# A change to a kernel

A Trainium2 kernel in Tile. Each change is traced through the code before it is run; then its result is given, and at the end why.

## The inputs

From the reference program:

~~~python
D_MODEL = 1024
BATCH = 1
SEQ = 256
DEPTH = 2
N_MIXERS = 2
N_A_LAYERS = (DEPTH + 1) // 2
N_B_LAYERS = DEPTH // 2
D_FF = ((8 * D_MODEL // 3 + 127) // 128) * 128
CHUNK = 128
A_DIM = 2 * D_MODEL
A_HEADS = 8
A_HEAD_DIM = A_DIM // A_HEADS
POOL_WINDOWS = (2, 4, 8, 16)
B_GROUPS = len(POOL_WINDOWS)
B_DIM = D_MODEL
B_GROUP_DIM = B_DIM // B_GROUPS
EPS = 1e-6
_first_inputs = first_inputs
_narrow_inputs = first_inputs
DEPTH_2 = 1
MLA_HEADS = 8
MLA_Q_RANK = 256
MLA_KV_RANK = 128
MLA_NOPE = 64
MLA_ROPE = 32
MLA_V = 64
ROPE_THETA = 10000.0
DSA_HEADS = 8
DSA_KV_HEADS = 2
DSA_HEAD_DIM = 64
IDX_HEADS = 8
IDX_DIM = 32
IDX_TOPK_MAX = 256
N_EXPERTS = 32
TOP_K = 4
D_EXPERT = D_MODEL
SWIGLU_ALPHA = 1.702
SWIGLU_LIMIT = 7.0
NORM_EPS = 1e-6
NEG_INF = -1e30
Q_BLOCK = 128
MOE_BLOCK = 128
MIX_WIDTH = MLA_HEADS * MLA_V + DSA_HEADS * DSA_HEAD_DIM
IN_WIDTH = sum(IN_SPLITS)
DEPTH_3 = 1
CHUNK_3 = 64
SB_HEAD_DIM = 64
SB_HEADS = D_MODEL // 128
SSM_WIDTH = D_MODEL // 2
def setup_inputs(seed=0):
    out = dict(first_inputs(seed))
    for name, value in second_inputs(seed + 1).items():
        if name != "x":
            out[name + "_2"] = value
    for name, value in third_inputs(seed + 2).items():
        if name != "x":
            out[name + "_3"] = value
    return out
def setup_inputs(seed=0):
    import zlib
    import numpy as np
    out = dict(_drawn_inputs(seed))
    spreads = {}
    factors = {'b_ada_2': 7.181,
     'g_pre_mix_2': 8.0,
     'g_post_mix_2': 8.0,
     'g_pre_ffn_2': 8.0,
     'g_post_ffn_2': 24.262,
     'g_q_a_2': 8.0,
     'g_kv_a_2': 8.0,
     'w_q_b_2': 4.879,
     'b_router_2': 8.0,
     'b_mlp1_2': 27.789,
     'b_mlp2_2': 64.0,
     'norm_mix_pre_3': 2.737,
     'norm_mix_post_3': 3.339,
     'b_gate_3': 26.876,
     'ssm_a_re_3': 64.0,
     'ssm_a_im_3': 44.136,
     'ssm_log_dt_3': 53.48,
     'ssm_b_re_3': 64.0,
     'ssm_b_im_3': 64.0,
     'ssm_c_re_3': 64.0,
     'ssm_c_im_3': 63.392,
     'ssm_b_glu_3': 39.221,
     'norm_xa_pre_3': 3.504,
     'norm_xa_post_3': 3.411,
     'norm_ffn_post_3': 3.904,
     'ffn_conv_b_3': 8.0}
    for name, (base, spread) in spreads.items():
        noise = np.random.default_rng([zlib.crc32(name.encode()), seed]).standard_normal(out[name].shape)
        drawn = base * np.exp(spread * noise) if base else spread * noise
        out[name] = jnp.asarray(drawn.astype(out[name].dtype))
    for name, factor in factors.items():
        out[name] = (out[name] * factor).astype(out[name].dtype)
    return out
~~~

## The kernel

This version passes the check below. Parts that the changes do not touch are left out, as marked.

~~~python
import itertools
import math
from contextlib import ExitStack, contextmanager
import numpy as np
import concourse.bass as bass
import concourse.tile as tile
from concourse import mybir
from concourse.masks import make_identity
from concourse._compat import with_exitstack
F32 = mybir.dt.float32
F32R = mybir.dt.float32r
I32 = mybir.dt.int32
# ... lines 13 to 15 left out
P = 128
T = 256
D = 1024
KT = D // P
# ... lines 20 to 33 left out
class Net:
    def __init__(self, ctx, tc, I):
        self.ctx, self.tc, self.nc, self.I = ctx, tc, tc.nc, I
        self.uid = 0
        pool = lambda name, bufs, **kw: ctx.enter_context(tc.tile_pool(name=name, bufs=bufs, **kw))
        self.const = pool("const", 1)
# ... lines 40 to 45 left out
        self.ident = self.const.tile([P, P], F32, name="ident")
# ... lines 47 to 56 left out
    def rings(self, split, right=0, left=0):
# ... lines 58 to 60 left out
        if self.ring_size != split:
# ... lines 62 to 65 left out
            if split:
                self.splitp = self.ring_scope.enter_context(self.tc.tile_pool(name=self.nm("splitp"), bufs=split, reuse_waits="tile"))
# ... lines 68 to 72 left out
    def nm(self, s):
        self.uid += 1
        return f"{s}_{self.uid}"
    def bank(self):
        return self.psum.tile([P, 512], F32, tag="b", name=self.nm("b"))
# ... lines 78 to 93 left out
        at = 0
# ... lines 95 to 113 left out
        xin = self.rawp.tile([P, 2, D], F32, tag="raw", name=self.nm("xin"))
# ... lines 115 to 126 left out
            ot = self.rawp.tile([P, 2, 512], F32, tag="raw", name=self.nm("ot"))
# ... lines 128 to 136 left out
    def split(self, hi, lo, src):
        a = self.nc.scalar.copy(hi, src)
        return a.ins, self.nc.vector.tensor_tensor(lo, src, hi.bitcast(F32), op=ALU.subtract).ins
# ... lines 140 to 148 left out
        mm = self.nc.tensor.matmul
        mm(out, whi, xhi, start=start, stop=False, skip_group_check=True)
        mm(out, whi, xlo, start=False, stop=False, skip_group_check=True)
        mm(out, wlo, xhi, start=False, stop=stop, skip_group_check=True)
# ... lines 153 to 172 left out
    def add_up(self, acc, tail, update, nxt, pool, fill=()):
# ... lines 174 to 206 left out
        ps = self.bank()
# ... lines 208 to 218 left out
        ps = self.bank()[:, :T]
# ... lines 220 to 237 left out
    def slot(self, dtype=F32):
        return self.rawp.tile([P, 2048], dtype, tag="raw", name=self.nm("raw"))
    def raw(self, src, k, n, load=True):
# ... lines 241 to 244 left out
    def unit(self, src, slot=False):
# ... lines 246 to 248 left out
    def parts(self, a, b, slot=False):
# ... lines 250 to 265 left out
        per = 2048 // (k * P)
# ... lines 267 to 320 left out
    def ffn(self, w_in, w_out, nxt, side, pieces=False, ready=(), fill=()):
# ... lines 322 to 324 left out
        with self.tc.tile_pool(name=self.nm("ffna"), bufs=3) as ap_:
# ... lines 326 to 364 left out
            A = {}
# ... lines 366 to 413 left out
    def sgu(self, w_in, w_s, b_s, w_out, vg, nxt):
        nc = self.nc
        A2 = 2048
        with self.tc.tile_pool(name=self.nm("sgu1"), bufs=1) as p1, \
                self.tc.tile_pool(name=self.nm("sgu3"), bufs=3) as p3:
# ... lines 419 to 429 left out
            nc.gpsimd.affine_select(wsT, wsT, pattern=[[0, 8], [1, P]], compare_op=ALU.is_ge, fill=0.0,
                                    base=0, channel_multiplier=-1)
# ... lines 432 to 463 left out
            WO = {}
# ... lines 465 to 496 left out
    def pool_mixer(self, w_in, w_grp, scale, w_out, nxt):
        nc = self.nc
        Z = 16
        with self.tc.tile_pool(name=self.nm("pm1"), bufs=1) as p1, \
                self.tc.tile_pool(name=self.nm("pm3"), bufs=3) as p3:
# ... lines 502 to 512 left out
            WO = {}
# ... lines 514 to 570 left out
    def ada_jobs(self, c, w, b, mod):
        nc = self.nc
        sc = self.const.tile([P, KT], F32, name=self.nm("sc"))
        sel = self.const.tile([P, 1], F32, name=self.nm("sel"))
# ... lines 575 to 579 left out
        def job(i):
            ps = self.bank()
            for q in range(2):
                raw = self.raw(w[512 * q:512 * (q + 1), 512 * i:512 * (i + 1)], 4, 512)
# ... lines 584 to 590 left out
        def turned():
            i, row = rows.pop()
            pt = self.bank()
            for z in range(4):
                nc.tensor.matmul(pt[:, z:z + 1], row[:, z * P:(z + 1) * P], sel, start=z == 0, stop=True, skip_group_check=True)
            nc.vector.tensor_tensor(mod[:, 4 * i:4 * i + 4], pt[:, 0:4], b()[:, 4 * i:4 * i + 4], op=ALU.add)
# ... lines 597 to 605 left out
    def places_job(self, scratch, pos):
        nc = self.nc
        self.places = scratch.tile([P, 4, T], F32, name=self.nm("places"))
# ... lines 609 to 638 left out
        ps = self.bank()
# ... lines 640 to 650 left out
    def softmax(self, pool, ps, scale, scales=None):
# ... lines 652 to 655 left out
        at = [sum(y.shape[1] for y in ps[:i]) for i in range(c + 1)]
# ... lines 657 to 670 left out
    def attn_turn(self, pool, pq, causal=True):
        nc = self.nc
        pt = self.bank()
# ... lines 674 to 679 left out
        nc.scalar.copy(pT[:, 0:2 * P], pt[:, 0:2 * P])
        o = 3 * P if causal else 2 * P
        nc.vector.tensor_copy(pT[:, o:], pt[:, o:])
# ... lines 683 to 687 left out
    def gain(self, pool, sc, g):
        ga = pool.tile([P, KT], F32, name=self.nm("ga"))
        self.nc.vector.scalar_tensor_tensor(ga, sc, 1.0, g, op0=ALU.add, op1=ALU.mult)
        return ga
    def route_begin(self, scratch):
        self.w_route = self.const.tile([P, KT, 32], F32, name=self.nm("w_route"))
# ... lines 694 to 699 stand in the diff
        both = self.small.tile([P, 2, KT], F32, tag="both", name=self.nm("both"), bufs=1)
        nc.vector.scalar_tensor_tensor(both[:, 0, :], sc, 1.0, V["g_pre_ffn"], op0=ALU.add, op1=ALU.mult)
        nc.vector.tensor_copy(both[:, 1, :], sh)
        slot = self.slot()
        t, row = slot[:, :T].rearrange("p (k e) -> p k e", k=KT), slot[:, T:2 * T]
        nc.gpsimd.dma_start(t, w.rearrange("(k p) n -> p k n", p=P))
        nc.gpsimd.dma_start(row[0:1, 0:32], b.rearrange("(o n) -> o n", o=1))
        nc.vector.memset(row[0:1, 32:32 + P], 1.0)
        ps = self.bank()
        mm(ps[:, 0:32], row[0:1, 32:32 + P], row[0:1, 0:32], start=True, stop=False, skip_group_check=True)
        for k in range(KT):
            mm(ps[:, 0:32], both[:, 1, k:k + 1].to_broadcast([P, P]), t[:, k, :], start=False, stop=k == KT - 1, skip_group_check=True)
        nc.scalar.copy(self.b_route, ps[:, 0:32])
        nc.vector.tensor_tensor(self.w_route, t, both[:, 0, :].unsqueeze(2).to_broadcast([P, KT, 32]), op=ALU.mult)
        nc.tensor.transpose(ps[:2 * KT, P:2 * P], both.rearrange("p z k -> p (z k)"), self.ident)
# ... lines 715 to 717 left out
    def attn2(self, V, mod, w_in, w_q_b, w_kv_b, w_o, nxt, mem):
        nc = self.nc
        mm = nc.tensor.matmul
        col = lambda i: mod[:, 8 * i:8 * i + 8]
        BIG = 2.0 ** 100
        outer = ExitStack()
        p1 = outer.enter_context(self.tc.tile_pool(name=self.nm("at1"), bufs=1))
        with self.tc.tile_pool(name=self.nm("at2"), bufs=2) as p2:
# ... lines 726 to 767 left out
            four = lambda: self.slot().rearrange("p (j t) -> p j t", j=KT)
# ... lines 769 to 828 left out
            top = []
# ... lines 830 to 891 left out
            scored, turned = {}, {}
            def scores(i):
# ... lines 894 to 918 left out
                order = [(z, qt) for z in range(2) for qt in range(2)]
                scored[i] = dict(zip(order, self.softmax(p2, [sc[k] for k in order], 96 ** -0.5 if i < 4 else 0.125, [rqk[:, qt:qt + 1] for _, qt in order] if i < 4 else None)))
            def turn(i):
                pq = scored.pop(i)
# ... lines 923 to 960 left out
            WO = {}
# ... lines 962 to 982 left out
        with self.tc.tile_pool(name=self.nm("at4"), bufs=2) as p4, self.tc.tile_pool(name=self.nm("at3"), bufs=2) as p3:
# ... lines 984 to 993 left out
    def post_norm(self, pool, acc, tail, g, gate=None, nxt=None, fills=((), (), ()), room=None):
# ... lines 995 to 1001 left out
        room = pool.tile([P, KT, T], F32, tag="pn", name=self.nm("pn"), bufs=1) if room is None else room
# ... lines 1003 to 1015 left out
        def scale(p):
# ... lines 1017 to 1047 left out
        if nxt is not None:
            nxt.begin()
        for p in range(KT // 2):
            for z in [slice(0, 1), slice(1, 2)] if p == 0 else [slice(0, 2)]:
                x, y = self.xT[:, 2 * p:2 * p + 2, :][:, z, :], part[p][:, z, :]
                with self.behind(done):
                    self.normed = nc.vector.tensor_tensor(y, y, rb.unsqueeze(1).to_broadcast([P, z.stop - z.start, T]), op=ALU.mult).ins
                late = p % 2 and (p == 1 or nxt is not None)
                i = (nc.gpsimd if late else nc.vector).tensor_tensor(x, x, y, op=ALU.add)
                if not late:
                    done = [i.ins]
            if nxt is not None:
                nxt.parts(p, pool)
                if p == 0 and self.begun:
# ... lines 1062 to 1071 stand in the diff
        top, p0, p6 = (pool(name, side="right") for name in ("mot", "mo0", "mo6"))
        p3, pb = pool("mo3", 4), pool("mob")
        own = lambda: p3.tile([P, 2048], F32, tag="wb", name=self.nm("wb"))
        places = itertools.cycle([self.slot] * 7 + [own] * 4 + [self.slot] * 3)
        place = lambda: next(places)()
        def load(src, n, t):
            t = t.rearrange("p (k n) -> p k n", n=n)
            nc.sync.dma_start(t, src)
            return t
        chosen_rows = lambda: px.tile([P, KT, T], F32, tag="xe", name=self.nm("xe")).rearrange("p k n -> p (k n)")
        def weights(a, b, other={}, late=False):
            a = a.rearrange("(p k) n -> p k n", k=KT)
            b = b.rearrange("(p k) n -> p k n", k=KT)
            if late:
                room = [self.slot() for _ in range(4)]
                return lambda u: load(a[:, u:u + 1, :], 2048, room[u % 4]), lambda u: load(b[:, 2 * u:2 * u + 2, :], D, room[u])
            wa = {u: load(a[:, u:u + 1, :], 2048, place()) for u in range(KT) if u not in other}
            wb = [load(b[:, 2 * u:2 * u + 2, :], D, place()) for u in range(4)]
            wa.update((u, load(a[:, u:u + 1, :], 2048, t())) for u, t in other.items())
            return wa, wb
        with self.tc.high_priority():
            before = top.tile([P, P], F32, name=self.nm("before"))
            allone = top.tile([P, P], F32, name=self.nm("allone"))
            nc.gpsimd.memset(before, 1.0)
# ... lines 1096 to 1108 stand in the diff
            p5 = first_pools.enter_context(tc.tile_pool(name=self.nm("mo5"), bufs=1, reuse_waits="tile"))
# ... lines 1110 to 1117 stand in the diff
            if mem:
                mem.whole(p6, 0)
            ssq = self.small.tile([P, 2], F32, tag="memss", name=self.nm("ssq"))
            with self.behind(early):
                nc.vector.tensor_reduce(ssq, router.ssq, axis=mybir.AxisListType.X, op=ALU.add)
            r2 = self.rstd_tok(ssq, D)
            with self.behind([self.powered]):
                crow = p0.tile([E, N], F32, name=self.nm("crow"))
                skip = p0.tile([P, N], F32, name=self.nm("skip"))
                nc.gpsimd.memset(skip, 0.0)
                c = 0
                for i, r in enumerate(order):
                    if r < FULL:
                        nc.gpsimd.memset(crow[:, c:c + 2], float(r))
                        nc.gpsimd.memset(skip[:, c + 1:c + 2], float(S))
                        c += 2
                    elif i == 0 or order[i - 1] < FULL:
                        n = 1
                        while i + n < len(order) and order[i + n] >= FULL:
                            n += 1
                        nc.gpsimd.iota(crow[:, c:c + n], pattern=[[1, n]], base=r, channel_multiplier=0, allow_small_or_imprecise_dtypes=True)
                        c += n
                drow = self.index(p0, [E, E], [[-1, E]], E - 1, 0)
                dcol = self.index(p0, [E, 1], [[0, 1]], E - 1, -1)
# ... lines 1142 to 1147 stand in the diff
            gate = p0.tile([P, 2, E], F32, name=self.nm("gate"))
            nms = []
            for h in range(2):
                m8 = p0.tile([P, 8], F32, name=self.nm("m8"))
                nc.vector.max(m8, lg[:, h, :E])
                nm_ = p0.tile([P, 2], F32, name=self.nm("nmx"))
# ... lines 1154 to 1157 left out
                rep = p0.tile([P, 40], F32, name=self.nm("rep"))
# ... lines 1159 to 1163 left out
        turned = [(h, slice(32 * i, 32 * i + 32), router.turned[i][:, h * T:(h + 1) * T].rearrange("p (a k) -> p k a", k=KT))
# ... lines 1165 to 1185 left out
        key = p0.tile([E, E], F32, name=self.nm("key"))
        dia = p0.tile([E, E], F32, name=self.nm("dia"))
        rank = p0.tile([E, 2], F32, name=self.nm("rank"))
# ... lines 1189 to 1193 left out
        perm = p0.tile([E, N], F32, name=self.nm("perm"))
# ... lines 1195 to 1199 left out
        slot = p0.tile([P, 2, E], F32, name=self.nm("slot"))
# ... lines 1201 to 1216 left out
        def chosen(out, rows, k):
# ... lines 1218 to 1222 left out
        xe0 = pb.tile([P, KT, S], F32, name=self.nm("xe0"))
        for some in range(0, KT, 4):
# ... lines 1225 to 1231 left out
            for k in range(4):
                chosen(xe0[:, some + k, :], ps[k // 2][:, k % 2, :], some + k)
# ... lines 1234 to 1236 left out
        with self.tc.tile_pool(name=self.nm("mo1"), bufs=1, reuse_waits="tile") as p1, \
                self.tc.tile_pool(name=self.nm("mo2"), bufs=2, reuse_waits="tile") as p2:
            def dispatch(oh, n):
                xe = chosen_rows().rearrange("p (k n) -> p k n", k=KT)[:, :, :n]
                for k in range(0, KT, 2):
                    ps = self.bank()
                    for z in range(2):
                        o = ps[:, z * n:(z + 1) * n]
                        for i, (t, h) in enumerate(((thi, 0), (thi, 1), (tlo, 0), (tlo, 1))):
                            mm(o, t[:, h, k + z, :], oh[:, h, :], start=z == 0 and i == 0, stop=i == 3, skip_group_check=True)
# ... lines 1247 to 1259 stand in the diff
                    if j in hooks:
                        hooks[j]()
                    if callable(wa) and q == 0:
                        w = wa(k)
                    elif not callable(wa):
                        w = wa[k]
                    for b in range(2):
                        mm(pq[q][64 * b:64 * b + 64, :], xe(k), chunk(w[:, 0, :], 2 * q + b), start=False,
# ... lines 1268 to 1283 stand in the diff
                for q in range(2):
                    av = a[:, q, :].rearrange("p (n z) -> p n z", z=2)
                    for i in range(2):
                        nc.tensor.transpose(pt[:, (2 * q + i) * P:(2 * q + i + 1) * P], av[:, :, i], self.ident)
                    nc.vector.tensor_copy(aT[:, q].rearrange("p z b s -> p (z b s)"), pt[:, q * T:(q + 1) * T])
                return aT
            def outer(aT, wb, y, z):
                py = self.bank()
                for k in range(KT):
                    q, b, i = k // 4, k // 2 % 2, k % 2
                    if i == 0:
                        w = wb(k // 2) if callable(wb) else wb[k // 2]
                    for c in range(2):
                        mm(py[64 * c:64 * c + 64, :], aT[:, q, i, b, :], w[:, k % 2, 512 * c:512 * c + 512], start=k == 0,
                           stop=k == KT - 1, tile_position=(0, 64 * c), skip_group_check=True)
                for c in range(2):
                    nc.scalar.copy(y[64 * z:64 * z + 64, 512 * c:512 * c + 512], py[64 * c:64 * c + 64, :])
# ... lines 1301 to 1318 left out
            gp, sp, ps = (self.bank() for _ in range(3))
            both = p2.tile([P, 2, 2, 2, S], F32, tag="aT", name=self.nm("both")).rearrange("p q z b s -> p q (z b s)")[:E]
            gate_r = p1.tile([P, 2, N], F32, name=self.nm("gate_r"))
            slot_r = p1.tile([P, 2, N], F32, name=self.nm("slot_r"))
            def turn():
                for h in range(2):
                    nc.tensor.transpose(gp[:E, h * P:(h + 1) * P], gate[:, h, :], self.ident)
                    nc.tensor.transpose(sp[:E, h * P:(h + 1) * P], slot[:, h, :], self.ident)
                nc.vector.tensor_copy(both[:, 0, :], gp[:E, :T])
                nc.vector.tensor_copy(both[:, 1, :], sp[:E, :T])
            def arrange():
                for z in range(2):
                    for h in range(2):
                        mm(ps[:, (2 * z + h) * N:(2 * z + h + 1) * N], both[:, z, h * P:(h + 1) * P], perm, start=z == 0 and h == 0,
# ... lines 1333 to 1339 stand in the diff
                b2s = self.slot()[:E, :D]
                nc.sync.dma_start(b2s, b2)
                gp = self.bank()
                gT = p2.tile([P, 2, 2, 2, S], F32, tag="aT", name=self.nm("gT")).rearrange("p q z b s -> p (q z b s)")[:E, :T]
                for h in range(2):
                    nc.tensor.transpose(gp[:E, h * P:(h + 1) * P], gate[:, h, :], self.ident)
                nc.vector.tensor_copy(gT, gp[:E, :T])
                for n in range(KT):
                    mm(self.acc_view(acc, n), b2s[:, n * P:(n + 1) * P], gT, start=False, stop=False, skip_group_check=True)
            got, opened = {}, {}
# ... lines 1350 to 1358 stand in the diff
            def first(c, wa):
# ... lines 1360 to 1366 stand in the diff
                    _, oh, i = got.pop(c)
                if z == 0:
                    opened[0] = rows()
                    n = min(2, N - c)
                    if c >= 0:
                        opened[1] = back(([oh[:, h, i:i + n].bitcast(F32) for h in range(2)], [gate_r[:, h, c:c + n] for h in range(2)]))
# ... lines 1373 to 1396 stand in the diff
                nc.vector.tensor_tensor_scan(ends, allone[:, :E], more, 0.0, op0=ALU.mult, op1=ALU.add)
                nc.vector.tensor_tensor(t, ends, more, op=ALU.subtract)
                nc.vector.tensor_scalar(t, t, float(S), 1.0, op0=ALU.mult, op1=ALU.add)
                nc.vector.tensor_tensor(t, t, base, op=ALU.subtract)
                key = p1.tile([P, 2, E], F32, name=self.nm("key"))
                for h in range(2):
                    nc.vector.tensor_tensor(key[:, h, :], slot[:, h, :], base, op=ALU.is_ge)
                    u = p2.tile([P, E], F32, tag="u", name=self.nm("u"))
                    nc.vector.tensor_tensor(u, slot[:, h, :], t, op=ALU.add)
                    nc.vector.tensor_tensor(key[:, h, :], key[:, h, :], u, op=ALU.mult)
                rest = p1.tile([1, 1], I32, name=self.nm("rest"))
                nc.vector.tensor_copy(rest, ends[0:1, E - 1:E])
# ... lines 1409 to 1415 stand in the diff
                wa, wb = weights(w1[bass.ds(e, 1)].rearrange("o a n -> (o a) n"), w2[bass.ds(e, 1)].rearrange("o a n -> (o a) n"))
                mine = [c, c + 1] if r < FULL else [c]
                c += len(mine)
                late = [n for n in range(3) if mem and r == VALUES + 2 * n]
                for n in late:
                    mem.fetch("v", n)
                acts = [first(i, wa) for i in mine]
# ... lines 1423 to 1438 stand in the diff
                nc.vector.tensor_scalar(u, ends, at[:, 0:1], None, op0=ALU.is_le)
                nc.vector.tensor_reduce(who[:, 0:1], u, axis=mybir.AxisListType.X, op=ALU.add)
# ... lines 1441 to 1448 stand in the diff
                    u = p2.tile([P, E], F32, tag="u", name=self.nm("u"))
                    v = p2.tile([P, E], F32, tag="v", name=self.nm("v"))
                    nc.vector.tensor_scalar(u, key[:, h, :], at[:, 1:2], None, op0=ALU.subtract)
                    nc.vector.tensor_scalar(v, u, 1.0, None, op0=ALU.is_ge)
                    nc.vector.scalar_tensor_tensor(v, u, float(S), v, op0=ALU.is_le, op1=ALU.mult)
                    nc.vector.tensor_tensor(u, u, v, op=ALU.mult)
                    nc.vector.tensor_reduce(gcol[:, 2 + h:3 + h], u, axis=mybir.AxisListType.X, op=ALU.add)
                    nc.vector.tensor_tensor(u, gate[:, h, :], v, op=ALU.mult)
                    nc.vector.tensor_reduce(gcol[:, h:h + 1], u, axis=mybir.AxisListType.X, op=ALU.add)
                    nc.vector.tensor_scalar(u[:, 0:1], gcol[:, 2 + h:3 + h], 1.0, None, op0=ALU.subtract)
                    nc.vector.tensor_scalar(oh[:, h, :], iot, u[:, 0:1], None, op0=ALU.is_equal)
# ... lines 1460 to 1466 stand in the diff
        outer_pools.close()
        self.rings(4)
        with self.tc.tile_pool(name=self.nm("mo4"), bufs=2) as p4, self.in_order():
            fills = [lambda: ahead.append(units())] if units else [], [], []
            if mem:
# ... lines 1472 to 1474 left out
            self.post_norm(p4, acc, [], V["g_post_ffn"], col(5), nxt, fills)
    def index(self, pool, shape, pattern, base, ch):
        t = pool.tile(shape, F32, name=self.nm("index"))
        self.nc.gpsimd.iota(t, pattern=pattern, base=base, channel_multiplier=ch, allow_small_or_imprecise_dtypes=True)
        return t
# ... lines 1480 to 1499 left out
    def ssm_jobs(self, scratch, a_re, a_im, log_dt, b_re, b_im, c_re, c_im):
# ... lines 1501 to 1508 left out
        S = {}
        def load():
            slot = self.slot()
            at = 0
# ... lines 1513 to 1533 left out
        def factors():
            decay = self.decay
            with self.tc.tile_pool(name=self.nm("ssp"), bufs=1) as p1:
# ... lines 1537 to 1596 left out
        def turned(i):
            ps = self.bank()
            for k in range(4):
                nc.tensor.transpose(ps[:, k * P:(k + 1) * P], S["blk"][:, 4 * k:4 * k + 4].rearrange("p r a c -> p (r a c)"), self.ident)
            nc.vector.tensor_copy(bT(i).rearrange("p k m -> p (k m)"), ps)
        def outof(i):
# ... lines 1603 to 1605 left out
            for a in range(2):
                for k in range(4):
                    nc.tensor.matmul(ps[64 * a:64 * a + 64, k * P:(k + 1) * P], cn[:, k, :], self.ident, start=k == 0, stop=True,
                                     tile_position=(0, 64 * a), skip_group_check=True)
# ... lines 1610 to 1626 left out
        def turn(b, i):
# ... lines 1628 to 1651 left out
        mm, tt, gt = nc.tensor.matmul, nc.vector.tensor_tensor, nc.gpsimd.tensor_tensor
# ... lines 1653 to 1677 left out
    def mix3(self, V, w_in, w_glu, w_a, w_s, w_out, nxt, units, ahead):
        nc = self.nc
        mm = nc.tensor.matmul
        BIG = 2.0 ** 100
        xhi, xlo = lambda k: self.xhi[:, k, :], lambda k: self.xlo[:, k, :]
        with self.tc.tile_pool(name=self.nm("mx1"), bufs=1, reuse_waits="tile") as p1, \
                self.tc.tile_pool(name=self.nm("mx4"), bufs=2, reuse_waits="tile") as pg:
# ... lines 1685 to 1688 left out
            with self.tc.tile_pool(name=self.nm("mx2"), bufs=1, reuse_waits="tile") as q1, \
                    self.tc.tile_pool(name=self.nm("mx3"), bufs=2, reuse_waits="tile") as q2:
# ... lines 1691 to 1699 left out
                def turn(i):
# ... lines 1701 to 1727 left out
                W = T + P
                parts = {}
# ... lines 1730 to 1757 left out
                def begin(i):
# ... lines 1759 to 1771 left out
                    for z in range(2):
# ... lines 1773 to 1775 left out
                        for o in (0, T):
                            nc.gpsimd.affine_select(e[:, o:o + P], e[:, o:o + P], pattern=[[1, P]], compare_op=ALU.is_gt, fill=0.0,
                                                    base=0, channel_multiplier=-1)
# ... lines 1779 to 1862 left out
            with self.tc.tile_pool(name=self.nm("mx5"), bufs=2) as p2:
# ... lines 1864 to 1909 left out
    def cross(self, V, wq, wo, nxt, units, ahead):
        nc = self.nc
        mm = nc.tensor.matmul
        with self.tc.tile_pool(name=self.nm("xa1"), bufs=1, side="right", reuse_waits="tile") as p1, \
                self.tc.tile_pool(name=self.nm("xa2"), bufs=2) as p2:
# ... lines 1915 to 1930 left out
            def turn(h):
# ... lines 1932 to 1955 left out
            S, U, V_, O = scores, turn, values, out
# ... lines 1957 to 1968 left out
    def conv_ffn(self, V, w_up, w_down, nxt, units):
# ... lines 1970 to 1974 left out
        with self.tc.tile_pool(name=self.nm("cv"), bufs=3) as ap_:
            raw, W, WO, gu, A = {}, {}, {}, {}, {}
# ... lines 1977 to 2055 left out
            self.post_norm(ap_, acc, [(WO[i], A[i]) for i in range(F - TAIL, F)], V["norm_ffn_post"], None, nxt,
                           room=self.slot().rearrange("p (k t) -> p k t", k=KT))
class Memory:
    def __init__(self, net, scratch, mem, g, wk, wv):
        self.net, self.mem, self.g, self.wk, self.wv = net, mem, g, wk, wv
        net.mk = scratch.tile([P, KT, T], F32, name=net.nm("mk"))
        net.mv = scratch.tile([P, 2, D], F32, name=net.nm("mv"))
        self.raws, self.units, self.late, self.m2f = {}, {}, None, []
    def start(self):
        net, nc, g = self.net, self.net.nc, self.g
# ... lines 2066 to 2093 left out
    def split(self, i):
        if i not in self.units:
            self.units[i] = self.net.unit(self.fetch("k", i // 2)[:, :, i % 2 * P:(i % 2 + 1) * P])
        return self.units[i]
    def key(self, i, a=0, b=KT):
        net, m2 = self.net, self.m2
# ... lines 2100 to 2118 left out
        return self.net.nc.vector.tensor_tensor(lo, src, hi.bitcast(F32), op=ALU.subtract).ins
# ... lines 2120 to 2124 left out
        net = self.net
# ... lines 2126 to 2137 left out
class Norm:
    lag = 1
    def __init__(self, net, g):
        self.net, self.g = net, g
    def begin(self):
        self.net.norm_begin()
    def parts(self, p, pool):
# ... lines 2145 to 2153 left out
        net = self.net
# ... lines 2155 to 2158 left out
        net.ssq = net.bank()
    def feed(self, p, pool):
        net = self.net
# ... lines 2162 to 2167 left out
class Router(Norm):
    def __init__(self, net):
        self.net = net
    def begin(self):
        net = self.net
        self.logits = net.bank()[:, 0:64].rearrange("p (h e) -> p h e", h=2)
        self.ssq = net.small.tile([P, 2, 4], F32, tag="ssq", name=net.nm("ssq"), bufs=1)
        self.turned = []
    def parts(self, p, pool):
        net, nc = self.net, self.net.nc
# ... lines 2178 to 2185 left out
        net, nc = self.net, self.net.nc
# ... lines 2187 to 2189 left out
class Nothing(Norm):
# ... lines 2191 to 2194 left out
    def parts(self, p, pool):
        pass
    square = parts
def model(ctx, tc, I, out, stages=None):
    net = Net(ctx, tc, I)
    nc = net.nc
    on = lambda s: stages is None or s in stages
    order = ["f00", "sgu", "f01", "f10", "pool", "f11", "ada", "attn", "moe", "mix3", "xa", "conv"]
# ... lines 2203 to 2219 left out
    V = {}
    if has("f00"):
        V = net.load_vecs(groups[:1], nc.sync)
# ... lines 2223 to 2225 left out
    def vectors():
        V.update(net.load_vecs(groups, nc.sync))
        V["mix3"], V["xa"], V["conv"] = (V.get(k) for k in ("norm_mix_pre", "norm_xa_pre", "norm_ffn_pre"))
    if not has("f00"):
        vectors()
    if has("ada"):
        mod = net.const.tile([P, 48], F32, name="mod")
        todo.remove("ada")
    def norm_of(s):
        if s == "attn":
            return Twice(net, lambda: V["fin"])
        if s == "moe":
            return route
        return Norm(net, lambda: V[s]) if s else Nothing()
    scratch = ctx.enter_context(tc.tile_pool(name="scratch", bufs=1, space=bass.MemoryType.DRAM))
    if has("moe"):
        net.route_begin(scratch)
# ... lines 2243 to 2248 stand in the diff
        with tc.tile_pool(name="first", bufs=2) as pool:
            if type(n) is Norm:
                with tc.high_priority():
                    for p in range(KT // 2):
                        n.parts(p, pool)
                for p in range(KT // 2):
# ... lines 2255 to 2258 left out
    if todo[0] != "moe":
        feed(todo[0])
    ada = net.ada_jobs(lambda: V["c"], I["w_ada_2"][0], lambda: V["b_ada"], mod) if "ada" in stages_on else [lambda: None] * 13
    ssm, mem = [lambda: None] * 15, None
# ... lines 2263 to 2265 left out
        mem = Memory(net, scratch, I["mem_3"][0], lambda: V["norm_mem"], I["xa_wk_3"][0], I["xa_wv_3"][0])
    places = net.places_job(scratch, I["positions_2"][0]) if has("attn") else lambda: None
# ... lines 2268 to 2270 left out
    turn = ssm[7:]
# ... lines 2272 to 2275 left out
    if not has("f00"):
        with tc.tile_pool(name="turn", bufs=2) as net.turnp:
# ... lines 2278 to 2282 left out
                mem.new = lambda: net.turnp.tile([P, 2, T], F32, tag="mem", name=net.nm("mem"))
# ... lines 2284 to 2292 left out
    ahead = []
    for i, s in enumerate(todo):
        after = todo[i + 1] if i + 1 < len(todo) else None
        nxt = norm_of(after)
        units, ahead = (ahead[0] if ahead else ()), []
# ... lines 2298 to 2308 left out
        if s in ("f00", "f01", "f10", "f11"):
            a, b = int(s[1]), int(s[2])
            net.turnp = scope.enter_context(tc.tile_pool(name=f"turn{a}", bufs=2)) if a else None
            ready, fill = [], []
            if s == "f11" and mem:
                mem.new = lambda: net.turnp.tile([P, 2, 2, T], F32, tag="both", name=net.nm("mk"))[:, 0]
                ready = [lambda i=i: mem.split(i) for i in range(2)]
                fill = [lambda i=i: mem.key(i) for i in range(2)]
            net.ffn(I["ffn_w_in"][a, b], I["ffn_w_out"][a, b], nxt, side[s], pieces=i == 0, ready=ready, fill=fill)
        elif s == "sgu":
            net.sgu(I["a_w_in"][0], I["a_w_s"][0], I["a_b_s"][0], I["a_w_out"][0], V["vg"], nxt)
        elif s == "pool":
# ... lines 2321 to 2327 stand in the diff
        elif s == "xa":
            k = lambda n: I[n + "_3"][0]
            net.cross(V, k("xa_wq"), k("xa_wo"), nxt, units, ahead)
        elif s == "conv":
            net.conv_ffn(V, I["ffn_w_up_3"][0], I["ffn_w_down_3"][0], nxt, units)
        elif s == "attn":
            net.attn2(V, mod, I["w_in_2"][0], I["w_q_b_2"][0], I["w_kv_b_2"][0], I["w_o_2"][0], nxt, mem)
# ... lines 2335 to 2368 left out
~~~

## The check

Each version is built for the chip and then run in the instruction-level simulator with its race detector on. The run must end, and the outputs must be finite and agree with the reference within bounds. A version can fail by a data race, a semaphore race, a deadlock, NaN or inf, wrong values, a read of memory that it has not written, or a refusal by the build. The simulator fills memory that was never written with NaN and refuses most reads of bytes that still belong to an earlier tile. Tile gives a tile its slot at its first write; tiles of one tag take their slots in the order in which the code first writes them, while other ready work may be reordered; a deadlock over slots is found when the kernel is built.

## Change 1, to the kernel above

~~~diff
--- before.py
+++ after.py
@@ -694,6 +694,17 @@
         self.b_route = self.const.tile([P, 32], F32, name=self.nm("b_route"))
         self.affine = self.const.tile([P, 2, KT], F32, name=self.nm("affine"))
         self.turned_affine = scratch.tile([2, D], F32, name=self.nm("turned_affine"))
+        self.b1 = scratch.tile([P, 2, 512], F32, name=self.nm("b1"))
+    def bias_parts(self, b1):
+        nc = self.nc
+        raw, parts = self.slot(), self.slot(F32R)[:, :1024].rearrange("p (z n) -> p z n", z=2)
+        for c in range(4):
+            nc.sync.dma_start(raw[32 * c:32 * c + 32, :], b1)
+        for c in range(4):
+            r = slice(32 * c, 32 * c + 32)
+            self.split(parts[r, 0, :].rearrange("p (q m) -> p q m", m=4), parts[r, 1, :].rearrange("p (q m) -> p q m", m=4),
+                       raw[r, :].rearrange("p (q c m) -> p q c m", c=4, m=4)[:, :, c, :])
+        nc.gpsimd.dma_start(self.b1, parts.bitcast(F32))
     def route(self, V, sh, sc, w, b):
         nc = self.nc
         mm = nc.tensor.matmul
@@ -1062,10 +1073,11 @@
                     done = self.begun[1:]
         for p in range(KT // 2 if nxt is not None else 0):
             nxt.square(p, pool)
-    def moe(self, V, mod, router, w1, b1, w2, b2, nxt, ahead, mem):
+    def moe(self, V, mod, router, w1, w2, b2, nxt, ahead, mem):
         nc, tc = self.nc, self.tc
         mm = nc.tensor.matmul
         E, S, FULL, G = 32, 64, 4, 4
+        HALF = 13
         col = lambda i: mod[:, 8 * i:8 * i + 8]
         outer_pools, first_pools, first_products = ExitStack(), ExitStack(), ExitStack()
         pool = lambda name, bufs=1, **side: outer_pools.enter_context(self.tc.tile_pool(name=self.nm(name), bufs=bufs, reuse_waits="tile", **side))
@@ -1096,13 +1108,17 @@
             nc.gpsimd.memset(allone, 1.0)
             nc.gpsimd.affine_select(before, before, pattern=[[1, P]], compare_op=ALU.is_gt, fill=0.0, base=0, channel_multiplier=-1)
             iot = self.index(top, [P, S], [[1, S]], 0, 0)
+            iot2 = self.index(top, [P, S], [[0, 2], [1, S // 2]], 0, 0)
             lg = top.tile([P, 2, 40], F32, name=self.nm("lg"))
             nc.vector.memset(lg[:, :, E:], 3e38)
         order = list(range(FULL, E - 1))
         for i in range(FULL):
             order.insert(7 + 6 * i, i)
         N = E - 1 + FULL
-        b1s = pb.tile([E, 2048], F32, name=self.nm("b1s"))
+        ranks = [r for r in order for _ in range(2 if r < FULL else 1)]
+        half = [r >= HALF for r in ranks]
+        quarter = pb.tile([P, 4, S // 2], F32, name=self.nm("quarter"))
+        halves = pb.tile([P, 2, 2, S], F32, name=self.nm("halves"))
         px = pool("mox")
         early = []
         if mem:
@@ -1110,8 +1126,9 @@
             p5.tile([P, 2944], F32, name=self.nm("space"))
             with self.tc.high_priority(), self.behind([self.normed]):
                 early = [mem.last_split(p5)]
+        b1 = pb.tile([P, 2, 512], F32R, name=self.nm("b1"))
+        nc.sync.dma_start(b1.bitcast(F32), self.b1)
         start = weights(w1[0], w2[0], {7: chosen_rows})
-        nc.sync.dma_start(b1s, b1)
         thi = self.xhi.rearrange("p j t -> p (j t)").rearrange("p (h k q) -> p h k q", h=2, k=KT)
         tlo = self.xlo.rearrange("p j t -> p (j t)").rearrange("p (h k q) -> p h k q", h=2, k=KT)
         with self.tc.high_priority():
@@ -1142,6 +1159,12 @@
                 for t in (drow[:, 0:1], dcol[0:1, :]):
                     nc.gpsimd.memset(t, -1e6)
                 ecol = self.index(p0, [E, 1], [[0, 1]], 0, 1)
+                for t, n in ((quarter, S // 2), (halves.rearrange("p q b s -> p (q b) s"), S)):
+                    for j in range(4):
+                        nc.gpsimd.memset(t[:, j, :], 0.0)
+                        nc.gpsimd.memset(t[32 * j:32 * j + 32, j, :], 1.0)
+                four = p0.tile([E, 4, 32], F32, name=self.nm("four"))
+                nc.gpsimd.tensor_copy(four, self.ident[0:E, 0:E].unsqueeze(1).to_broadcast([E, 4, E]))
             for h in range(2):
                 nc.vector.scalar_tensor_tensor(lg[:, h, :E], router.logits[:, h, :], r2[:, h:h + 1], self.b_route, op0=ALU.mult, op1=ALU.add)
             mask = p0.tile([P, 2, E], F32, name=self.nm("mask"))
@@ -1247,13 +1270,36 @@
                     for z in range(2):
                         chosen(xe[:, k + z, :], ps[:, z * n:(z + 1) * n], k + z)
                 return xe
-            def inner(xe, sel, wa, hooks={}):
-                chunk = lambda w, c: w.rearrange("p (q c m) -> p q c m", c=4, m=4)[:, :, c, :]
+            def activate(v, l):
+                v = v.rearrange("p (n g) -> p n g", g=2)
+                g = p2.tile([P, T], F32, tag="g", name=self.nm("g"))
+                nc.vector.tensor_scalar(g, v[:, :, 0], 7.0, None, op0=ALU.min)
+                nc.vector.tensor_scalar(l, v[:, :, 1], 7.0, -7.0, op0=ALU.min, op1=ALU.max)
+                sg = p2.tile([P, T], F32, tag="sg", name=self.nm("sg"))
+                nc.scalar.activation(sg, g, AF.Sigmoid, scale=1.702)
+                nc.vector.scalar_tensor_tensor(l, l, 1.0, g, op0=ALU.add, op1=ALU.mult)
+                nc.vector.tensor_tensor(l, l, sg, op=ALU.mult)
+            chunk = lambda w, c: w.rearrange("p (q c m) -> p q c m", c=4, m=4)[:, :, c, :]
+            def inner_half(xe, who, w):
+                sel = p2.tile([P, P], F32R, tag="sel2", name=self.nm("sel"))
+                nc.vector.tensor_scalar(sel, quarter.rearrange("p c s -> p (c s)"), who, None, op0=ALU.mult)
+                ps = self.bank()
+                for z in (1, 0):
+                    mm(ps, sel, b1[:, z, :], start=z == 1, stop=False, skip_group_check=True)
+                for k in range(KT):
+                    for c in range(4):
+                        mm(ps[32 * c:32 * c + 32, :], xe(k), chunk(w[k][:, 0, :], c), start=False, stop=k == KT - 1,
+                           tile_position=(0, 32 * c), skip_group_check=True)
+                a = p2.tile([P, 2, T], F32, tag="a", name=self.nm("a"))
+                activate(ps, a[:, 0, :])
+                return a
+            def inner(xe, who, wa, hooks={}):
+                sel = p2.tile([P, 2, P], F32R, tag="sel2", name=self.nm("sel2"))
+                nc.vector.tensor_scalar(sel, halves.rearrange("p q b s -> p q (b s)"), who, None, op0=ALU.mult)
                 pq = [self.bank(), self.bank()]
                 for q in range(2):
-                    for b in range(2):
-                        mm(pq[q][64 * b:64 * b + 64, :], sel, chunk(b1s, 2 * q + b), start=True, stop=False,
-                           tile_position=(0, 64 * b), skip_group_check=True)
+                    for z in (1, 0):
+                        mm(pq[q], sel[:, q, :], b1[:, z, :], start=z == 1, stop=False, skip_group_check=True)
                 together = KT if callable(wa) else 4
                 steps = [(k, q) for k in range(together) for q in range(2)] + [(k, q) for q in range(2) for k in range(together, KT)]
                 for j, (k, q) in enumerate(steps):
@@ -1268,16 +1314,25 @@
                            stop=k == KT - 1, tile_position=(0, 64 * b), skip_group_check=True)
                 a = p2.tile([P, 2, T], F32, tag="a", name=self.nm("a"))
                 for q in range(2):
-                    v = pq[q].rearrange("p (n g) -> p n g", g=2)
-                    g = p2.tile([P, T], F32, tag="g", name=self.nm("g"))
-                    l = a[:, q, :]
-                    nc.vector.tensor_scalar(g, v[:, :, 0], 7.0, None, op0=ALU.min)
-                    nc.vector.tensor_scalar(l, v[:, :, 1], 7.0, -7.0, op0=ALU.min, op1=ALU.max)
-                    sg = p2.tile([P, T], F32, tag="sg", name=self.nm("sg"))
-                    nc.scalar.activation(sg, g, AF.Sigmoid, scale=1.702)
-                    nc.vector.scalar_tensor_tensor(l, l, 1.0, g, op0=ALU.add, op1=ALU.mult)
-                    nc.vector.tensor_tensor(l, l, sg, op=ALU.mult)
+                    activate(pq[q], a[:, q, :])
                 return a
+            def turned_half(a):
+                pt = self.bank()[:, :T].rearrange("p (z s) -> p z s", z=2)
+                aT = p2.tile([P, 2, 4, S // 2], F32, tag="aT", name=self.nm("aTh"))
+                av = a[:, 0, :].rearrange("p (n z) -> p n z", z=2)
+                for i in range(2):
+                    nc.tensor.transpose(pt[:, i, :], av[:, :, i], self.ident)
+                nc.vector.tensor_copy(aT.rearrange("p z c s -> p z (c s)"), pt)
+                return aT
+            def outer_half(aT, w, y, z):
+                py = self.bank()
+                for k in range(KT):
+                    for c in range(2):
+                        o = 64 * c + 32 * (k % 2)
+                        mm(py[o:o + 32, :], aT[:, k % 2, k // 2, :], w[k // 2][:, k % 2, 512 * c:512 * c + 512], start=k < 2,
+                           stop=k >= KT - 2, tile_position=(0, o), skip_group_check=True)
+                for c in range(2):
+                    nc.scalar.copy(y[64 * z:64 * z + 64, 512 * c:512 * c + 512], py[64 * c:64 * c + 64, :])
             def turned(a):
                 pt = self.bank()
                 aT = p2.tile([P, 2, 2, 2, S], F32, tag="aT", name=self.nm("aT"))
@@ -1333,7 +1388,12 @@
                            stop=True, skip_group_check=True)
                 nc.vector.tensor_tensor(slot_r, ps[:, 2 * N:4 * N].rearrange("p (h n) -> p h n", h=2), skip.unsqueeze(1).to_broadcast([P, 2, N]), op=ALU.subtract)
                 nc.vector.tensor_copy(gate_r.rearrange("p h n -> p (h n)"), ps[:, :2 * N])
-            a0 = inner(lambda k: xe0[:, k, :], self.ident[0:E, 0:1].to_broadcast([E, S]), start[0], {3: turn, 6: arrange})
+            who4 = p1.tile([P, N + 1], F32, name=self.nm("who4"))
+            pw = self.bank()
+            mm(pw[:, 0:N], four.rearrange("e a c -> e (a c)"), perm, start=True, stop=True, skip_group_check=True)
+            mm(pw[:, N:N + 1], four.rearrange("e a c -> e (a c)"), self.ident[0:E, 0:1], start=False, stop=True, skip_group_check=True)
+            nc.vector.tensor_copy(who4, pw[:, 0:N + 1])
+            a0 = inner(lambda k: xe0[:, k, :], who4[:, N:N + 1], start[0], {3: turn, 6: arrange})
             acc = self.acc_begin()
             first_products.close()
             def bias():
@@ -1350,9 +1410,11 @@
             def prepare(c):
                 n = min(G if c else G - 1, N - c)
                 oh = p2.tile([P, 2, G, S], F32R, tag="oh", name=self.nm("oh"))
+                cuts = [0] + [i for i in range(1, n) if half[c + i] != half[c + i - 1]] + [n]
                 for h in range(2):
-                    nc.vector.tensor_tensor(oh[:, h, :n], iot.unsqueeze(1).to_broadcast([P, n, S]),
-                                            slot_r[:, h, c:c + n].unsqueeze(2).to_broadcast([P, n, S]), op=ALU.is_equal)
+                    for i, j in zip(cuts, cuts[1:]):
+                        nc.vector.tensor_tensor(oh[:, h, i:j], (iot2 if half[c + i] else iot).unsqueeze(1).to_broadcast([P, j - i, S]),
+                                                slot_r[:, h, c + i:c + j].unsqueeze(2).to_broadcast([P, j - i, S]), op=ALU.is_equal)
                 xe = dispatch(oh[:, :, :n, :].rearrange("p h g s -> p h (g s)"), n * S)
                 for i in range(n):
                     got[c + i] = xe, oh, i
@@ -1360,7 +1422,9 @@
                 if c not in got:
                     prepare(c)
                 xe, _, i = got[c]
-                return inner(lambda k: xe[:, k, i * S:(i + 1) * S], perm[:, c:c + 1].to_broadcast([E, S]), wa)
+                if half[c]:
+                    return inner_half(lambda k: xe[:, k, i * S:i * S + S // 2], who4[:, c:c + 1], wa)
+                return inner(lambda k: xe[:, k, i * S:(i + 1) * S], who4[:, c:c + 1], wa)
             def second(c, a, wb):
                 z = (c + 1) % 2
                 if c >= 0:
@@ -1373,24 +1437,26 @@
                 elif c == 0:
                     opened[1] = back(([oh0[:, h:h + 1, :].bitcast(F32) for h in range(2)], [gate[:, h, 0:1] for h in range(2)]),
                                      ([oh[:, h, i:i + 1].bitcast(F32) for h in range(2)], [gate_r[:, h, c:c + 1] for h in range(2)]))
-                outer(a, wb, opened[0], z)
+                (outer_half if c >= 0 and half[c] else outer)(a, wb, opened[0], z)
                 if z == 1 or c == N - 1:
                     close(opened[0], opened[1], z + 1, c == 0, c == N - 1)
             a0 = turned(a0)
             prepare(0)
             second(-1, a0, start[1])
             def beyond():
-                full = p1.tile([E, 1], F32, name=self.nm("full"))
-                nc.vector.tensor_scalar(full, rank[:, 1:2], float(FULL), None, op0=ALU.is_lt)
-                nc.vector.tensor_scalar(dia, self.ident[:E, :E], full, None, op0=ALU.mult)
+                room = p1.tile([E, 4], F32, name=self.nm("room"))
+                for i, (bound, op, n) in enumerate(((FULL, ALU.is_lt, S), (HALF, ALU.is_ge, -S // 2), (E - 1, ALU.is_ge, S // 2))):
+                    nc.vector.tensor_scalar(room[:, i:i + 1], rank[:, 1:2], float(bound), float(n), op0=op, op1=ALU.mult)
+                nc.vector.tensor_reduce(room[:, 3:4], room[:, 0:3], axis=mybir.AxisListType.X, op=ALU.add)
+                nc.vector.tensor_scalar(dia, self.ident[:E, :E], room[:, 3:4], None, op0=ALU.mult)
                 ps2 = self.bank()
                 mm(ps2[:, :E], allone[:E, :], dia, start=True, stop=True, skip_group_check=True)
                 base = p1.tile([P, E], F32, name=self.nm("base"))
-                nc.vector.tensor_scalar(base, ps2[:, :E], 1.0, float(S), op0=ALU.add, op1=ALU.mult)
+                nc.vector.tensor_scalar(base, ps2[:, :E], float(S), None, op0=ALU.add)
                 more = p1.tile([P, E], F32, name=self.nm("more"))
                 t = p1.tile([P, E], F32, name=self.nm("t"))
                 nc.vector.tensor_tensor(more, cnt, base, op=ALU.is_gt)
-                for i in range(1, 3):
+                for i in range(1, 4):
                     nc.vector.scalar_tensor_tensor(t, base, float(S * i), cnt, op0=ALU.add, op1=ALU.is_lt)
                     nc.vector.tensor_tensor(more, more, t, op=ALU.add)
                 ends = p1.tile([P, E], F32, name=self.nm("ends"))
@@ -1409,7 +1475,11 @@
                 at = p1.tile([P, 2], F32, name=self.nm("at"))
                 nc.vector.memset(at, 0.0)
                 eid = p1.tile([1, 1], I32, name=self.nm("eid"))
-                return ends, key, rest, at, eid
+                ps2 = self.bank()
+                mm(ps2[:, 0:1], four.rearrange("e a c -> e (a c)"), ecol, start=True, stop=True, skip_group_check=True)
+                ecol4 = p1.tile([P, 1], F32, name=self.nm("ecol4"))
+                nc.vector.tensor_copy(ecol4, ps2[:, 0:1])
+                return ends, key, rest, at, eid, ecol4
             c = 0
             for r in order:
                 e = nc.sync.value_load(ids[0:1, c:c + 1], min_val=0, max_val=E - 1)
@@ -1423,16 +1493,16 @@
                 if c < N and c not in got:
                     prepare(c)
                 for i, a in zip(mine, acts):
-                    second(i, turned(a), wb)
+                    second(i, (turned_half if half[i] else turned)(a), wb)
                 if r == VALUES - 2:
                     bias()
-                    ends, key, rest, at, eid = beyond()
+                    ends, key, rest, at, eid, ecol4 = beyond()
                 for n in late:
                     mem.value(n, lambda: p2.tile([P, 2, T], F32, tag="a", name=self.nm("mv")))
             units = self.first_units(*ahead.pop(0)) if ahead else None
             if mem:
                 mem.fetch("v", 3)
-            count = nc.values_load(rest[0:1, 0:1], min_val=0, max_val=16)
+            count = nc.values_load(rest[0:1, 0:1], min_val=0, max_val=E)
             with tc.For_i(0, count, 1):
                 who = p2.tile([P, 2], F32, tag="who", name=self.nm("who"))
                 u = p2.tile([P, E], F32, tag="u", name=self.nm("u"))
@@ -1441,8 +1511,8 @@
                 nc.vector.tensor_copy(eid, who[0:1, 0:1])
                 e = nc.sync.value_load(eid[0:1, 0:1], min_val=0, max_val=E - 1)
                 wa, wb = weights(w1[bass.ds(e, 1)].rearrange("o a n -> (o a) n"), w2[bass.ds(e, 1)].rearrange("o a n -> (o a) n"), late=True)
-                sel = p2.tile([E, 1], F32, tag="sel", name=self.nm("sel"))
-                nc.vector.tensor_tensor(sel, ecol, who[:E, 0:1], op=ALU.is_equal)
+                sel = p2.tile([P, 1], F32, tag="chosen", name=self.nm("chosen"))
+                nc.vector.tensor_tensor(sel, ecol4, who[:, 0:1], op=ALU.is_equal)
                 oh = p2.tile([P, 2, S], F32R, tag="oh1", name=self.nm("oh1"))
                 gcol = p2.tile([P, 4], F32, tag="gcol", name=self.nm("gcol"))
                 for h in range(2):
@@ -1460,7 +1530,7 @@
                 xe = dispatch(oh, S)
                 ohT = back(([oh[:, h:h + 1, :].bitcast(F32) for h in range(2)], [gcol[:, h:h + 1] for h in range(2)]))
                 y = rows()
-                outer(turned(inner(lambda k: xe[:, k, :], sel.to_broadcast([E, S]), wa)), wb, y, 0)
+                outer(turned(inner(lambda k: xe[:, k, :], sel, wa)), wb, y, 0)
                 close(y, ohT, 1, False, True)
                 nc.vector.tensor_scalar(at[:, 0:1], at[:, 0:1], 1.0, None, op0=ALU.add)
                 nc.vector.tensor_scalar(at[:, 1:2], at[:, 1:2], float(S), None, op0=ALU.add)
@@ -2243,6 +2313,7 @@
         route = Router(net)
     def router():
         net.route(V, mod[:, 24:32], mod[:, 32:40], I["w_router_2"][0], I["b_router_2"][0])
+        net.bias_parts(I["b_mlp1_2"][0])
     def feed(s):
         n = norm_of(s)
         n.begin()
@@ -2321,7 +2392,7 @@
             net.pool_mixer(I["b_w_in"][0], I["b_w_grp"][0], V["b_scale"], I["b_w_out"][0], nxt)
         elif s == "moe":
             k = lambda n: I[n + "_2"][0]
-            net.moe(V, mod, route, k("w_mlp1"), k("b_mlp1"), k("w_mlp2"), k("b_mlp2"), nxt, ahead, mem)
+            net.moe(V, mod, route, k("w_mlp1"), k("w_mlp2"), k("b_mlp2"), nxt, ahead, mem)
         elif s == "mix3":
             k = lambda n: I[n + "_3"][0]
             net.mix3(V, k("w_in"), k("ssm_w_glu"), k("w_branch_attn"), k("w_branch_ssm"), k("w_out"), nxt, units, ahead)
~~~

### Trace

1. Hunks in order.
- `route_begin`/`bias_parts`: DRAM tile `self.b1` [128,2,512]; two `raw` slots; four loads, four splits, one store.
- `moe` head: `b1` argument dropped, `HALF = 13`, `iot2`, `ranks`, `half`; `b1s` gives way to `quarter`, `halves` and an F32R `b1` in `pb`.
- Constants: memsets of `quarter` and `halves`; `four` [32,4,32] in `p0`.
- `activate`, `inner_half`, a new `inner`; tag `sel2` in `p2`.
- `turned_half`, `outer_half`; tag `aT`, one bank each.
- `who4`, bank `pw`.
- `prepare`, `first`, `second`: one-hots cut by kind.
- `beyond`: `room`, `base`, one more `more` trip, `ecol4`.
- Tail loop: `max_val=E`, `sel` of 128 partitions.
- Callers.

2. Bias layout. `raw[32c:32c+32]` holds all 32 experts' 2048 values, and `"p (q c m)"` with c=4, m=4 gives q=128. Chunk c is 128×4 = 512 values, which equals one z row of `parts`. Partition 32c+e therefore holds chunk c of expert e, hi in z=0 and lo in z=1. Each split starts its operands in quadrant c, so the vector subtract has both SBUF inputs in one quadrant. The four splits fill all 128 partitions and 1024 columns before `nc.gpsimd.dma_start(self.b1, parts.bitcast(F32))`, so the store reads no unwritten byte.

3. Does that DMA cast? The Trainium skill says a float32r destination always casts and that a cast needs GpSimd. Both ends here are F32: `parts.bitcast(F32)` into an F32 tile, then `nc.sync.dma_start(b1.bitcast(F32), self.b1)`. The HWDGE load is plain. The stored bits are the rounded ones made by `split`. Whether the builder objects to an F32R operand that a DMA filled is not stated, so a small refusal risk stays. Tile tracks the store and load on the DRAM tile.

4. Selection. `four[e,a,c]` is ident[e,c], so `pw[32a+e, n] = perm[e,n]`. The second product, with `start=False`, goes to column 35, whose bit the first product's `start=True` cleared over the whole bank. It overwrites, giving expert 0. `who4` reads columns 0 to 35, all written.
`quarter[32j+e, j, :]` is 1, so `sel[32j+e, (c s)]` is nonzero only for c=j and the chosen e. The product puts chunk c's bias in rows 32c to 32c+31. For `halves`, j = 2q+b puts chunk 2q+b in rows 64b of `pq[q]`, as the removed `chunk(b1s, 2 * q + b)` did.

5. Accumulation bits in `inner_half`. The z=1 product has `start=True` over all four quadrants and 512 columns. z=0 and all 32 tiled products have `start=False` and add. Outputs start at 0, 32, 64, 96, matching `tile_position=(0, 32 * c)`. All use one row tile, so the row-tile collision does not arise.

6. Feature order. Column 16q+4c+m belongs to hidden feature 8q+2c+m//2. In a chunk, activation index n = 2q+m//2; `"p (n z)"` splits that into q and i. `aT[q, i, c, s]` is feature 8q+2c+i. `w2` is viewed `(p k)` with k=8, so k = 2c+i; `aT[:, k % 2, k // 2, :]` and `w[k // 2][:, k % 2]` agree. Only `a[:, 0, :]` is written in a half activation, and only that is read.

7. `outer_half`: does it lose the sum over odd k? For c=0, k=0,2,4,6 go to rows 0 to 31 and k=1,3,5,7 to rows 32 to 63, not added in `outer_half`. `start=k < 2` opens each of four quadrants once, so no group's bits are cleared by another. The two partial sums reach y rows s and s+32. `iot2` with pattern `[[0, 2], [1, S // 2]]` is 0..31 twice, so the one-hot for slot s has both columns set, `back` gives both rows the same gate and `close` adds them. Dispatch duplicates columns, of which only the first 32 are read. The suspicion closes. The two-dimension pattern on a flat [P,64] tile has 64 elements on both sides; whether `iota` accepts it is not shown by a printed line.

8. Order by hand. `order` is 4..10, 0, 11..15, 1, 16..20, 2, 21..25, 3, 26..30. Columns: 0-6, 7-8, 9-13, 14-15, 16-20, 21-22, 23-27, 28-29, 30-34, N=35. Half begins at column 11. First group 0-2: cuts [0,3]. Group 11-14: ranks 13, 14, 15, 1, cuts [0,3,4], `iot2` then `iot`. Last group 31-34: one cut run, all `iot2`. Pairs start at odd c, as do the groups from 3, so `i:i + n` stays in one group. Column -1 is guarded by `c >= 0 and half[c]`.

9. Overflow. `room` is 64 for rank<4, -32 for rank≥13, and +32 again at rank 31, expert 0. `base` is 128, 64, 32, and 64 for expert 0. Thresholds 32, 96, 160, 224 would cover even a count of 256 at base 32; the `is_gt` and `range(1, 4)` give them. `t` = prior·64+1−base makes keys 1..64 per block, covered by `u>=1` and `u<=S`. Slot 32 of a half expert misses `iot2` and has key 1, so it is neither lost nor doubled.
Count bound: 1024 choices allow at most 31 experts above 32, with ranks 13 to 30 giving 18 blocks at 33 each. That exceeds the old 16, and `max_val=E` admits it.

10. Tail loop. `ecol4` is e at partition 32a+e, exact in fp32. `who[:, 0:1]` is reduced over all 128 partitions. `sel` [P,1] is a legal pointer scalar for `inner`, and `wa` is callable there as before.

11. PSUM and slots. `pw` is first written before `pq`, and its only reader is the `who4` copy. `gp`, `sp`, `ps` are first written inside the hooks, so `pw` can be free by then. `beyond` takes a second bank after the first one's reader. `inner_half` holds one bank instead of two. `bias_parts` takes two raw slots whose users wait for input DMAs and the splits. Step 1's places for `router()` are partly omitted, but no cycle appears.

12. Space. Removed: 8192 bytes. Added: `b1` 4096, `halves` 1024, `quarter` 512, `sel2` 2048, `four` 512, `iot2` 256, `who4` about 160, `ecol4` about 32. Net is near +450 bytes over several pools; the total cannot be formed. `aT` at 1024 bytes fits the tag's 2048.

13. New GpSimd work. The memsets and `tensor_copy` touch SBUF only. Each ones-memset rewrites a quadrant after its zero-memset of the same bytes, an order Tile keeps.

14. Weighing. No certain fault appears. Remaining risks are a refusal over the DMA-filled F32R operand, the `iota` pattern, or tight space. The riskiest new access is the split y rows of `outer_half`, closed by `iot2` setting both columns in `prepare`. The forecast is that the version passes.

Verdict before the run: it passes the check (chance of passing: 77 in 100).

### Result

The version passed the check.

## Why change 1 passed

A near version was refused by the build:

~~~text
ValueError: Not enough space for pool "sgu3_288" with 16 kb per partition, max_allocated=0 in MemoryType.SB. There was 13.375 kb per partition left
  Pool allocated at kernel.py:418
  line 2434, in kernel: kernel_body(tc, args, out)
~~~

From that version to this one (the hunks that bear on the fault; 2 others are left out):

~~~diff
--- before.py
+++ after.py
@@ -695,14 +695,15 @@
         self.affine = self.const.tile([P, 2, KT], F32, name=self.nm("affine"))
         self.turned_affine = scratch.tile([2, D], F32, name=self.nm("turned_affine"))
+        self.b1 = scratch.tile([P, 2, 512], F32, name=self.nm("b1"))
     def bias_parts(self, b1):
         nc = self.nc
-        raw = self.slot()
-        self.b1 = self.const.tile([P, 2, 512], F32R, name=self.nm("b1"))
+        raw, parts = self.slot(), self.slot(F32R)[:, :1024].rearrange("p (z n) -> p z n", z=2)
         for c in range(4):
             nc.sync.dma_start(raw[32 * c:32 * c + 32, :], b1)
         for c in range(4):
             r = slice(32 * c, 32 * c + 32)
-            self.split(self.b1[r, 0, :].rearrange("p (q m) -> p q m", m=4), self.b1[r, 1, :].rearrange("p (q m) -> p q m", m=4),
+            self.split(parts[r, 0, :].rearrange("p (q m) -> p q m", m=4), parts[r, 1, :].rearrange("p (q m) -> p q m", m=4),
                        raw[r, :].rearrange("p (q c m) -> p q c m", c=4, m=4)[:, :, c, :])
+        nc.gpsimd.dma_start(self.b1, parts.bitcast(F32))
     def route(self, V, sh, sc, w, b):
         nc = self.nc
@@ -1126,4 +1127,6 @@
             with self.tc.high_priority(), self.behind([self.normed]):
                 early = [mem.last_split(p5)]
+        b1 = pb.tile([P, 2, 512], F32R, name=self.nm("b1"))
+        nc.sync.dma_start(b1.bitcast(F32), self.b1)
         start = weights(w1[0], w2[0], {7: chosen_rows})
         thi = self.xhi.rearrange("p j t -> p (j t)").rearrange("p (h k q) -> p h k q", h=2, k=KT)
@@ -1279,9 +1282,9 @@
             chunk = lambda w, c: w.rearrange("p (q c m) -> p q c m", c=4, m=4)[:, :, c, :]
             def inner_half(xe, who, w):
-                sel = p2.tile([P, P], F32R, tag="sel", name=self.nm("sel"))
+                sel = p2.tile([P, P], F32R, tag="sel2", name=self.nm("sel"))
                 nc.vector.tensor_scalar(sel, quarter.rearrange("p c s -> p (c s)"), who, None, op0=ALU.mult)
                 ps = self.bank()
                 for z in (1, 0):
-                    mm(ps, sel, self.b1[:, z, :], start=z == 1, stop=False, skip_group_check=True)
+                    mm(ps, sel, b1[:, z, :], start=z == 1, stop=False, skip_group_check=True)
                 for k in range(KT):
                     for c in range(4):
@@ -1297,5 +1300,5 @@
                 for q in range(2):
                     for z in (1, 0):
-                        mm(pq[q], sel[:, q, :], self.b1[:, z, :], start=z == 1, stop=False, skip_group_check=True)
+                        mm(pq[q], sel[:, q, :], b1[:, z, :], start=z == 1, stop=False, skip_group_check=True)
                 together = KT if callable(wa) else 4
                 steps = [(k, q) for k in range(together) for q in range(2)] + [(k, q) for q in range(2) for k in range(together, KT)]
~~~

The change is built around a bias table laid out by chunk, 2 × 512 × 4 = 4096 bytes per partition. The place most easily broken was where that table lives between `bias_parts` and `moe`.

In the near version it was `self.b1 = self.const.tile([P, 2, 512], F32R, ...)`. `const` is opened in `Net` and stays open through every stage, so the 4 KiB also counted while `sgu` ran. There the build refused `sgu3`: 16 KB wanted, 13.375 KB left.

The passing version holds the table in a DRAM tile, `self.b1 = scratch.tile(...)`. It makes the split in a borrowed `raw` slot and stores it with `nc.gpsimd.dma_start(self.b1, parts.bitcast(F32))`. `moe` loads it into `pb`, a pool opened only there. By the message's figure, 13.375 + 4 = 17.375 KB is then left for `sgu3`, 1.375 KB more than it needs.

The deciding rule is in the message: a pool must fit in what the open pools leave. The code supplies the lifetimes. The values hold too: both DMA ends are F32, all 128 partitions of `parts` are written first, and `halves` and `quarter` pick the chunk as the old `chunk(b1s, 2 * q + b)` did, while `who` picks the expert.

On a chip. No chip run of this version is shown, and a pass in the simulator leaves that open.

The trace in hindsight. The forecast was right. Steps 2 to 4 decided it on layout and selection, and steps 7 to 9 on the half blocks; the recounts of N = 35, the first half column 11, the bases 128, 64, 32 and 64, and the 18 blocks all hold. Step 12 is the thin one: it adds `b1` at 4096 bytes and reaches about +450 bytes, but does not ask in which pool and for how long the table stands, which is what broke the near version. Step 7 closes on `back` and the closing product, whose lines are left out, so its summing of the two y rows was a guess in part. The pass settles, for build and simulator, the F32R operand filled by DMA, the two-dimension `iota` pattern and the space.

To carry over. When a change prepares a table early for a later stage, count its bytes against every stage during which its pool stays open, not only the stage that uses it; here 4 KiB in `const` left too little for `sgu3`.
